# A change to a kernel

A Trainium2 kernel in Tile. Each change is traced through the code before it is run; then its result is given, and at the end why.

## The inputs

From the reference program:

~~~python
D_MODEL = 1024
BATCH = 1
SEQ = 256
DEPTH = 2
HGRN_WIDTH = D_MODEL // 2
HGRN_HEAD_DIM = 128
HGRN_HEADS = HGRN_WIDTH // HGRN_HEAD_DIM
HGRN_CHUNK = 64
HGRN_PROJ = 4 * HGRN_WIDTH
RWKV_WIDTH = D_MODEL // 2
RWKV_HEAD_DIM = 64
RWKV_HEADS = RWKV_WIDTH // RWKV_HEAD_DIM
RWKV_DECAY_LORA = 64
RWKV_AAA_LORA = 64
RWKV_GATE_LORA = 128
RWKV_LN_EPS = 64e-5
RWKV_PROJ = 3 * RWKV_WIDTH + RWKV_DECAY_LORA + RWKV_AAA_LORA + RWKV_GATE_LORA
AR_PROJ = HGRN_PROJ + RWKV_PROJ
ATTN_HEADS = 8
ATTN_HEAD_DIM = D_MODEL // ATTN_HEADS
MOBA_BLOCK = 256
MOBA_TOPK = 3
MOBA_QCHUNK = 64
ROPE_THETA = 10000.0
D_FF = 4 * D_MODEL
PLE_DIM = 256
N_EVEN = (DEPTH + 1) // 2
N_ODD = DEPTH // 2
NORM_EPS = 1e-6
DEPTH_2 = 1
CHUNK = 64
D_MIX = D_MODEL
C_CONV = D_MIX // 4
CONV_WIDTH = 31
N_HEADS = 8
HEAD_DIM = 64
D_ATT = N_HEADS * HEAD_DIM
D_Q_LAT = 256
D_KV_LAT = 128
IDX_HEADS = 8
IDX_DIM = 64
TOPK_MAX = 256
Q_BLOCK = 128
C_POOL = D_MIX // 4
POOL_WINDOWS = (2, 4, 8, 16)
N_GROUPS = 4
def setup_inputs(seed=0):
    out = dict(first_inputs(seed))
    for name, value in second_inputs(seed + 1).items():
        if name != "x":
            out[name + "_2"] = value
    return out
def setup_inputs(seed=0):
    import zlib
    import numpy as np
    out = dict(_drawn_inputs(seed))
    spreads = {}
    factors = {'hgrn_lb': 3.672,
     'hgrn_onorm': 2.802,
     'rwkv_w2': 8.0,
     'rwkv_a2': 3.958,
     'rwkv_kk': 8.0,
     'rwkv_ka': 2.883,
     'rwkv_ln_w': 3.048,
     'rwkv_ln_b': 6.899,
     'q_norm': 8.0,
     'k_norm': 8.0,
     'norm1_g_2': 8.0,
     'conv_b_2': 8.0,
     'conv_ln_g_2': 8.0,
     'conv_ln_b_2': 8.0,
     'q_norm_g_2': 8.0,
     'kv_norm_g_2': 8.0,
     'w_uq_2': 3.973,
     'w_uk_2': 3.839,
     'pool_scale_2': 7.923,
     'norm2_g_2': 6.173,
     'router_g_b_2': 8.0,
     'router_e_b_2': 8.0}
    for name, (base, spread) in spreads.items():
        noise = np.random.default_rng([zlib.crc32(name.encode()), seed]).standard_normal(out[name].shape)
        drawn = base * np.exp(spread * noise) if base else spread * noise
        out[name] = jnp.asarray(drawn.astype(out[name].dtype))
    for name, factor in factors.items():
        out[name] = (out[name] * factor).astype(out[name].dtype)
    return out
~~~

## The kernel

This version passes the check below. Parts that the changes do not touch are left out, as marked.

~~~python
from contextlib import ExitStack, nullcontext
import numpy as np
import concourse.bass as bass
import concourse.tile as tile
# ... lines 5 to 11 stand in the diff
AF = mybir.ActivationFunctionType
ALU = mybir.AluOpType
AX = mybir.AxisListType
PSUM = bass.MemoryType.PSUM
S = 256
D = 1024
KT = 8
# ... lines 19 to 23 left out
KORD = [2, 3, 4, 5, 6, 7, 0, 1]
PLACE = dict(al=0, bd00=1, bd01=2, bd10=3, bd11=4, rh=5, rx=6, vx=7, vt=8, bkt=9, Ekr0=10, Ekr1=11, Ebr0=12, Ebr1=13,
             bon=14, gt=15, hE=16, n1=17, bc=18, hq=1, hv=2, hg=3, xn0=10, xn1=11, lora=12, Lc=13, eL=14, kp=15, yy0=12, yy1=13, oo=1,
# ... lines 27 to 40 left out
def tile_body(ctx, tc, a, out, stop=None, dbg=None):
    nc = tc.nc
    V, A, G, T = nc.vector, nc.scalar, nc.gpsimd, nc.tensor
# ... lines 44 to 50 stand in the diff
    w0 = ctx.enter_context(tc.tile_pool(name="w0", bufs=1))
    pa = ctx.enter_context(tc.tile_pool(name="pa", bufs=4, space=PSUM))
    ppool = []
    def psa():
        return pa.tile([128, 512], F32, name="acc")
# ... lines 56 to 60 left out
        if dbg is not None and name in dbg:
# ... lines 62 to 64 left out
    for tb in range(2):
# ... lines 66 to 77 left out
    def col(name, i=0, n=1):
        o, _ = COLS[name]
        return cols[:, o + i:o + i + n]
    def row_bcast(pool, name, src, n, eng=None, tag=None):
        t = pool.tile([128, n], F32, name=name, tag=tag or name)
        (eng or nc.scalar).dma_start(t, src.partition_broadcast(128))
        return t
    def slab(src, k, n, parts=1):
        t = wpool[-1].tile([128, k, n], F32, name="w", tag=wturn[0], padded_shape=[128, 2048 // n, n])
        wturn.append(wturn.pop(0))
        m = n // parts
# ... lines 89 to 124 stand in the diff
        G.tensor_tensor(outap, outap, mhalf[:, :n], ALU.pow)
    def token_rstd(name, src=None):
        ss = w0.tile([128, 2, 2], F32, name="ss", bufs=2)
        src = x if src is None else src
        rs = keep.tile([128, 2], F32, name=name)
        def part(h):
            for tb in range(2):
                junk = w0.tile([128, 512], BF16, name="junk", bufs=1)
# ... lines 133 to 138 left out
    def full_rstd(name, src=None):
# ... lines 140 to 144 left out
        for k0 in range(0, len(kts), 2):
# ... lines 146 to 153 left out
    def scaled(i, dst, src, s):
        if i % 2:
            A.activation(dst, src, AF.Copy, scale=s)
        else:
            V.tensor_scalar(dst, src, s, None, op0=mult)
    def plain(i, dst, src):
        if i % 2:
            A.copy(dst, src)
# ... lines 162 to 171 stand in the diff
                part(h)
        return xT, half, finish
# ... lines 174 to 184 stand in the diff
        else:
            order = [(h, k0) for h in range(ncol // 512) for k0 in range(0, nkt, 4)]
        for h, k0 in order:
            if first:
                acc = accs[h]
# ... lines 190 to 200 stand in the diff
                    mid()
            if k0 == order[-1][1]:
                for tb in range(2):
                    consume(tb, h, acc[tb])
# ... lines 205 to 209 left out
    def out2(yT):
        acc = [[psa() for tb in range(2)] for h in range(2)]
        def rows(w, h, ks, tbs=range(2)):
# ... lines 213 to 235 stand in the diff
        yield
    cond = keep.tile([128, 8], F32, name="cond")
    mc = keep.tile([128, 3, 4, 4], F32, name="mc")
    mcf = mc.rearrange("p g (s h) i -> p (g s) (h i)", s=2)
    def modulation():
        for g in range(3):
            acc = mp[-1].tile([128, 2048], F32, name="macc")
            for k in range(KT):
                w = wm.tile([128, 2048], F32, name="wm", tag="w")
                with tc.issue_after(last[0].ins):
                    nc.sync.dma_start(w, a["mod_w"][k * 128:(k + 1) * 128, g * 2048:(g + 1) * 2048])
                for q in range(4):
                    ac, wq = acc[:, q * 512:(q + 1) * 512], w[:, q * 512:(q + 1) * 512]
# ... lines 249 to 266 left out
    def mixer0():
        es = ctx.enter_context(ExitStack())
        R = es.enter_context(tc.tile_pool(name="R0", bufs=1))
        RW = es.enter_context(tc.tile_pool(name="R0w", bufs=2))
# ... lines 271 to 279 left out
        def t2(shape, name):
            return RW.tile(shape, F32, name=name, tag="t2", bufs=5)
        dg = R.tile([128, 2, 128], F32, name="dg")
        ss = R.tile([128, 4], F32, name="ss0")
        for tb in range(2):
            junk = wsp[-1].tile([128, D], BF16, name="sq0", tag="s")
            A.activation(junk, x[:, tb, :], AF.Square, accum_out=ss[:, tb:tb + 1])
# ... lines 287 to 293 stand in the diff
        for k0 in range(0, KT, 2):
            p = psb()
            for tb in range(2):
                for i in range(2):
# ... lines 298 to 304 stand in the diff
        omu = R.tile([128, 14], F32, name="omu")
        V.tensor_scalar(omu, col("mu", 0, 14), -1.0, 1.0, op0=mult, op1=add)
        hw0 = R.tile([128, 8], F32, name="hw0")
        V.tensor_scalar(hw0, col("w0", 0, 8), 0.5, None, op0=mult)
        ka2 = R.tile([128, 8], F32, name="ka2")
        V.tensor_scalar(ka2[:, 0:4], col("k_a", 0, 4), 0.5, None, op0=mult)
        V.tensor_scalar(ka2[:, 4:8], col("k_a", 0, 4), -0.5, 1.0, op0=mult, op1=add)
# ... lines 312 to 315 left out
        V.tensor_reduce(lt[:, :, 0:1], lb3, AX.X, amax)
        V.tensor_tensor(lt[:, :, 1:4], lb3, lt[:, :, 0:1].to_broadcast([128, 4, 3]), sub)
# ... lines 318 to 322 left out
        def tick(n=1):
# ... lines 324 to 335 stand in the diff
            e = RW.tile([128, S + 1], F32, name="ext")
# ... lines 337 to 348 stand in the diff
        A.activation(gd, gd, AF.Tanh, scale=0.5)
        V.tensor_scalar(gd, gd, 0.5, 0.5, op0=mult, op1=add)
        la = w0.tile([128, 2, 4, S], F32, name="la", tag="aTh")
        kkx = w0.tile([128, 2, 4, S], F32, name="kkx", tag="aTl")
        ld, ta, kx, kk = la[:, 0], la[:, 1], kkx[:, 0], kkx[:, 1]
        for s, dst in ((0, ld), (1, ta)):
            for j2 in range(2):
                p = psb()
                for i in range(2):
                    j = 2 * j2 + i
                    T.matmul(p[:, i * 256:(i + 1) * 256], lora[:, s, j * 128:(j + 1) * 128], wa, start=True, stop=True)
                    A.activation(dst[:, j, :], p[:, i * 256:(i + 1) * 256], AF.Tanh, scale=0.5,
                                 bias=hw0[:, s * 4 + j:s * 4 + j + 1])
# ... lines 362 to 379 left out
        for j in range(4):
# ... lines 381 to 390 stand in the diff
        L4 = Lc.rearrange("p j (b s t) -> p (j b) s t", b=2, s=2)
        tot = R.tile([128, 8, 2], F32, name="tot")
        V.tensor_copy(tot, L4[:, :, :, 63])
        V.tensor_tensor(L4[:, :, 0, :], L4[:, :, 0, :], tot[:, :, 0:1].to_broadcast([128, 8, 64]), sub)
        V.tensor_tensor(ld, Lc, ld, sub)
# ... lines 396 to 398 left out
        A.activation(Lc, Lc, AF.Exp, scale=-1.0)
# ... lines 400 to 403 left out
        for j2 in range(2):
# ... lines 405 to 420 left out
        V.tensor_scalar(ta, ta, 0.5, 0.5, op0=mult, op1=add)
# ... lines 422 to 425 left out
        for m in range(2):
            for h in range(2):
# ... lines 428 to 431 left out
                V.tensor_tensor(t[s], (ta, kp)[m][s], Lc[s], mult)
# ... lines 433 to 439 stand in the diff
            G.memset(t, 0.0)
# ... lines 441 to 449 left out
        for b in range(2):
            bs = slice(b * 128, b * 128 + 128)
# ... lines 452 to 491 left out
        bon = r4([128, 4, S], "bon")
# ... lines 493 to 562 left out
        def levels():
# ... lines 564 to 585 left out
            for l in range(5, 7):
                for b in range(2):
                    for hh in range(2):
                        g = first(l, b, hh)
                        if last:
                            then(*last)
# ... lines 592 to 598 stand in the diff
        def chain():
            SAs = [t2([128, 512], f"SA{b}") for b in range(2)]
            def inner(b):
                ps = psb()
                for h in range(8):
                    hs = slice(h * 64, h * 64 + 64)
                    T.matmul(ps[:, hs], Tu[:, 8 * b + h, :], X[b][:, hs], start=True, stop=True)
                A.copy(SAs[b], ps)
# ... lines 607 to 614 left out
            for h in range(2):
                hs = slice(h * 64, h * 64 + 64)
# ... lines 617 to 626 left out
            for b in range(2):
# ... lines 628 to 649 left out
                ys.append(y)
                yield
            for b in range(2):
                bs = slice(b * 128, b * 128 + 128)
                p = psb()
                for j in range(4):
# ... lines 656 to 669 stand in the diff
            A.activation(hE[:, j, :], hE[:, j, :], AF.Ln, bias=1.0, scale=lt[:, j, 6:7])
        V.tensor_tensor(n1, hE, n1, sub)
        A.activation(hE, n1, AF.Exp)
        V.tensor_scalar(hE, hE, -0.5, 0.5, op0=mult, op1=add)
# ... lines 674 to 677 left out
        for j2 in range(2):
            def useq(i, p):
# ... lines 680 to 689 stand in the diff
        G.memset(ST, 0.0)
        for l in range(9):
            if l == 0:
                for b in range(2):
                    bs = slice(b * 128, b * 128 + 128)
                    p = psa()
                    for h in range(4):
                        T.matmul(p[:, h * 128:(h + 1) * 128], hE[:, h, bs], q[:, h, bs], start=True, stop=True)
# ... lines 698 to 744 left out
        for b in range(2):
            p = psa()
            for h in range(4):
                hs = slice(h * 128, h * 128 + 128)
# ... lines 749 to 758 left out
        hg = h4([128, 4, S], "hg")
        for j2 in range(2):
            def useg(i, p):
                j = 2 * j2 + i
                th = RW.tile([128, S], F32, name="th")
# ... lines 764 to 780 stand in the diff
        xT, half, finish = xf
# ... lines 782 to 785 left out
        acc = [[psa() for h in range(2)] for tb in range(2)]
# ... lines 787 to 822 stand in the diff
                xs = x[:, tb, h * 512:(h + 1) * 512]
                V.scalar_tensor_tensor(xs, acc[tb][h], rs2[:, tb:tb + 1], xs, op0=mult, op1=add)
        up(0)
        rows = None
        for j in range(32):
# ... lines 828 to 831 left out
            if j == 8:
                rows = ple_rows(l)
# ... lines 834 to 837 left out
        es.close()
        return rows
# ... lines 840 to 848 stand in the diff
        ss = work.tile([128, 2, 2], F32, name="pss")
# ... lines 850 to 861 stand in the diff
        G.tensor_tensor(rh, ss[:, :, 0], ss[:, :, 1], add)
        rsqrt_small(rh, rh, 1.0 / D, EPS)
        G.tensor_scalar(rh, rh, 0.5, None, op0=mult)
        for tb in range(2):
            A.activation(pg[:, tb, :], pg[:, tb, :], AF.Copy, scale=rh[:, tb:tb + 1])
        return pg, rh
    def ple(l, rows, xf, mid):
        pg, rh = rows
        xT, half, _ = xf
        half(1)
        def gate(tb, h, p):
            th = work.tile([128, 512], F32, name="th")
# ... lines 874 to 878 left out
    def attention(oT, xf):
        es = ctx.enter_context(ExitStack())
        R = es.enter_context(tc.tile_pool(name="R1", bufs=1, reuse_waits="tile"))
        RW = es.enter_context(tc.tile_pool(name="R1w", bufs=3, reuse_waits="tile"))
# ... lines 883 to 896 left out
        xT, half, finish = xf
# ... lines 898 to 961 left out
        def probs_turned(h):
            e = state[h]
            p = psb()
            for i, o in enumerate((0, 2, 1)):
                T.transpose(p[:, i * 128:(i + 1) * 128], e[:, o * 128:(o + 1) * 128], ident)
            eT = state[h] = RW.tile([128, 384], F32, name="eT", bufs=8)
            A.copy(eT, p[:, 0:384])
        def values(h):
            hs, eT = slice(h * 128, h * 128 + 128), state[h]
# ... lines 971 to 977 stand in the diff
                for f, h in plan.get(n[0], ()):
# ... lines 979 to 1004 left out
    def second(R, mcf, yT, raw, turned, last_square, ss2, consts):
        es = ctx.enter_context(ExitStack())
        R2 = es.enter_context(tc.tile_pool(name="R2", bufs=1))
        RW = es.enter_context(tc.tile_pool(name="R2w", bufs=2))
        RD = es.enter_context(tc.tile_pool(name="R2d", bufs=3))
        RL = es.enter_context(tc.tile_pool(name="R2l", bufs=1))
        def t2(name, slot):
            return R2.tile([128, 2, 16 + S], F32, name=name, tag=f"t{slot}")
# ... lines 1013 to 1033 left out
        gate1 = R.tile([128, D], F32, name="gate1", tag="gate1")
        raw[:] = turned(0)
        spread(gate1, lambda i: mcf[:, 2, i:i + 1], psa)
        raw[:] += turned(4)
        rsB = t2("rsB", 0)[:, 0, 0:S]
        p = psa()[:, 0:256]
        for tb in range(2):
            last_square(tb)
# ... lines 1042 to 1065 stand in the diff
        proj(1024, lambda i, p: A.copy(av[:, i, :], p))
        def useg(i, p):
            th = RW.tile([128, S], F32, name="cgt")
            A.activation(th, p, AF.Tanh, scale=0.5)
            V.scalar_tensor_tensor(u[:, i, 30:], th, 1.0, av[:, i, :], op0=add, op1=mult)
        proj(1280, useg)
        kib = t2("kib", 1)[:, :, 0:S]
        with tc.issue_after(after.ins):
# ... lines 1074 to 1100 left out
        for tb in range(2):
# ... lines 1102 to 1109 left out
        for tb in range(2):
            T.transpose(p[:, tb * 128:(tb + 1) * 128], ck[:, tb * 128:(tb + 1) * 128], ident)
        ks = R2.tile([128, 4], F32, name="ks")
        for tb in range(2):
# ... lines 1114 to 1116 left out
        for tb in range(2):
# ... lines 1118 to 1121 left out
        for tb in range(2):
# ... lines 1123 to 1156 left out
        for tb in range(2):
            for i in range(2):
                T.matmul(p[:, tb:tb + 1], csq[:, i, tb * 128:(tb + 1) * 128], ones[:, 0:1], start=(i == 0), stop=(i == 1))
        A.copy(rq, p[:, 0:2])
        rsqrt_small(rq, rq, 1.0 / 256, EPS)
        G.tensor_scalar(rq, rq, 0.125, None, op0=mult)
        qT = R2.tile([128, 4, S], F32, name="qT", tag="q")
        for j in range(4):
            p = psb()[:, 0:256]
            mm_feat(p, w_uq, cg, 2, j * 128)
            A.copy(qT[:, j, :], p)
# ... lines 1168 to 1174 stand in the diff
            for b in range(2):
                nk = 128 * (b + 1)
                o = 0 if b == 0 else 128
                p = psa()
                p2 = p[:, 0:2 * nk].rearrange("p (h k) -> p h k", h=2)
                T.matmul(p2, qT[:, j, b * 128:(b + 1) * 128], kbd[j][:, :, 0:nk], start=True, stop=True)
                st = RW.tile([128, 8], F32, name="dst", bufs=4)
                eb = e[:, :, o:o + nk]
# ... lines 1183 to 1195 left out
        def context(j, e):
            po = psb()
            for i in range(2):
                p = psb()
                for n, o in enumerate((0, 1, 2)):
                    T.transpose(p[:, n * 128:(n + 1) * 128], e[:, i, o * 128:(o + 1) * 128], ident)
                eT = RW.tile([128, 384], F32, name="deT")
                plain(i, eT, p[:, 0:384])
                h = 2 * j + i
                ps = po[i * 64:(i + 1) * 64, :]
# ... lines 1206 to 1212 stand in the diff
            G.memset(s2[:, :, 0:16], 0.0)
# ... lines 1214 to 1221 left out
            G.tensor_tensor(pm, pm, pe[:, :, 16:], sub)
        def pooled():
# ... lines 1224 to 1230 stand in the diff
            cv = tcv("cv")
            cv2 = tcv("cv2")[:, 0, :]
            for w in range(31):
                order = tc.issue_after(chosen.ins) if w >= W0 else nullcontext()
                with order:
# ... lines 1236 to 1265 left out
            for tb in range(2):
                V.tensor_scalar(ct[:, tb, :], p[:, tb * 256:(tb + 1) * 256], mv[:, tb, 0:1], mv[:, tb, 2:3], op0=sub, op1=mult)
# ... lines 1268 to 1272 left out
            for i in range(2):
                yh = RW.tile([128, S], F32, name="yh", tag="hf", bufs=4)
# ... lines 1275 to 1282 stand in the diff
        for j in range(4):
            e2 = soft(j + 1) if j < 3 else None
            if j == 2:
                last_product = out2(yT)
            after = context(j, e)
# ... lines 1288 to 1309 left out
        return es, lambda mid: last_product.send((mixres, mid)), rwg
    ahead, loads = [], []
    def fetch(slot, src, n=512):
        t = slot[0].tile([128, 4, 512], F32, name="ew", tag=slot[1])[:, :, 0:n]
# ... lines 1314 to 1320 stand in the diff
            k = i // 8 * 4 + i % 4
            ahead.append(fetch(slot, w[0:4, k * 128:(k + 1) * 128, :]))
# ... lines 1323 to 1347 left out
    def moe(consts, mcf, plg, rstd):
        es = ctx.enter_context(ExitStack())
        R3 = es.enter_context(tc.tile_pool(name="R3", bufs=1))
        RW = es.enter_context(tc.tile_pool(name="R3w", bufs=2))
# ... lines 1352 to 1356 left out
        for tb in range(2):
# ... lines 1358 to 1386 left out
        V.scalar_tensor_tensor(el, oh[0], BIG, el, op0=mult, op1=add)
# ... lines 1388 to 1390 left out
        for dst, e in pairs:
# ... lines 1392 to 1400 left out
        acc = [[psa() for h in range(2)] for tb in range(2)]
# ... lines 1402 to 1405 left out
        slot = R3.tile([128, 2, 2], F32, name="slot")
# ... lines 1407 to 1423 left out
        V.scalar_tensor_tensor(slot4, fl, 992.0, rsel, op0=mult, op1=add)
# ... lines 1425 to 1433 left out
        V.tensor_reduce(cmax[:, 0:1], p[:, 64:96], AX.X, amax)
        def count_rounds():
            V.tensor_tensor(cmax[:, 1:8], cmax[:, 0:1].to_broadcast([128, 7]), thr, ALU.is_gt)
# ... lines 1437 to 1447 stand in the diff
            og = RW.tile([128, 2, 128], F32, name="og", bufs=1)
            if big is None:
# ... lines 1450 to 1452 left out
            for tb, (c0, c1) in enumerate(cc):
                V.tensor_scalar(oo[:, tb, :], iota, c0, rs[:, tb:tb + 1], op0=ALU.is_equal, op1=mult)
# ... lines 1455 to 1490 left out
            for c, n in ((0, 512), (512, 256), (768, 256)) if done else ((0, 512), (512, 512)):
# ... lines 1492 to 1499 left out
                for tb in range(2):
                    T.matmul(acc[tb][c // 512][:, c % 512:c % 512 + n], ogT[:, tb * 128:(tb + 1) * 128], y,
# ... lines 1502 to 1505 left out
        fr = R3.tile([128, 2], F32, name="frs")
# ... lines 1507 to 1513 stand in the diff
            junk = w0.tile([128, 512], BF16, name="junk", bufs=1)[:, 0:n]
            A.activation(junk, part, AF.Square, accum_out=ss[:, k, tb:tb + 1])
            if c + n < D:
                V.tensor_tensor(xf[tb][:, c:c + n], part, fg[:, c:c + n], mult)
                if k == 0:
                    V.tensor_scalar(ss[:, 3, tb:tb + 1], ss[:, 0, tb:tb + 1], 1.0 / D, EPS, op0=mult, op1=add)
                else:
                    V.scalar_tensor_tensor(ss[:, 3, tb:tb + 1], ss[:, k, tb:tb + 1], 1.0 / D, ss[:, 3, tb:tb + 1],
                                           op0=mult, op1=add)
            else:
# ... lines 1524 to 1527 left out
                e1 = A.activation(xf[tb][:, 512:D], xf[tb][:, 512:D], AF.Copy, scale=fr[:, tb:tb + 1])
                ends[:] = [e0, e1]
                for hs, eng in ((slice(0, 512), nc.sync), (slice(512, D), nc.scalar)):
                    eng.dma_start(out[tb * 128:(tb + 1) * 128, hs], xf[tb][:, hs])
        fg = None
        sg = R3.tile([128, 4], F32, name="sg")
        for g in range(8):
# ... lines 1535 to 1541 stand in the diff
            group(sg if g else slot4, a["exp_w1"][es4], a["exp_w3"][es4], a["exp_w2"][es4], acc, False, g == 7,
# ... lines 1543 to 1549 stand in the diff
                for h in range(2):
                    plain(i, sums[:, i, h * 512:(h + 1) * 512], acc[i][h])
        rounds = nc.values_load(cint[0:1, 0:1], min_val=0, max_val=7)
        with tc.If(rounds > 0):
# ... lines 1554 to 1564 left out
            for tb in range(2):
                o = wsp[-1].tile([128, D], F32, name="o", tag="s")
                V.scalar_tensor_tensor(o, sums[:, tb, :], rs4[:, tb:tb + 1], fg, op0=mult, op1=mult)
# ... lines 1568 to 1574 stand in the diff
    e0.close()
    RM = ctx.enter_context(tc.tile_pool(name="RM", bufs=1, reuse_waits="tile"))
    wm = ctx.enter_context(tc.tile_pool(name="wm", bufs=6, reuse_waits="tile"))
    part = modulation()
    xf = x_to_features("xT", col("mlp_norm0", 0, 8), "rsf0")
    dense_tok(aT, KT, a["w_out_ar"], D, residual, mid=lambda: xf[1](0), first=True)
    dump("x1", x)
    xp = x_to_features("aT")
    e1 = ctx.enter_context(ExitStack())
    work = e1.enter_context(tc.tile_pool(name="work1", bufs=2, reuse_waits="tile"))
    rows = ffn(0, 2, xf, lambda: xp[1](0))
    dump("x2", x)
    xa = x_to_features("xT", col("attn_norm1", 0, 8), "rs1")
# ... lines 1588 to 1594 stand in the diff
    es.close()
    e1 = ctx.enter_context(ExitStack())
    work = e1.enter_context(tc.tile_pool(name="work2", bufs=2, reuse_waits="tile"))
    dump("x4", x)
    xq = x_to_features("aT")
    rows = ffn(1, 3, xg, lambda: xq[1](0))
# ... lines 1601 to 1610 left out
    def turned(k0):
        res = []
        for k in range(k0, k0 + 4, 2):
# ... lines 1614 to 1617 left out
            res += [p[:, 0:256], p[:, 256:512]]
        return res
    def both():
        for tb in range(2):
            mean_square(ss2, tb, 0, 512, 0)
    ple(1, rows, xq, both)
# ... lines 1624 to 1631 stand in the diff
    rs3 = keep.tile([128, 2], F32, name="rs3")
# ... lines 1633 to 1640 left out
    def turn(tb, k0, n, copy):
# ... lines 1642 to 1648 left out
        for tb in range(2):
# ... lines 1650 to 1666 left out
    we = ctx.enter_context(tc.tile_pool(name="we", bufs=1, reuse_waits="tile"))
    wl = ctx.enter_context(tc.tile_pool(name="wl", bufs=1, reuse_waits="tile"))
# ... lines 1669 to 1755 left out
~~~

## The check

Each version is built for the chip and then run in the instruction-level simulator with its race detector on. The run must end, and the outputs must be finite and agree with the reference within bounds. A version can fail by a data race, a semaphore race, a deadlock, NaN or inf, wrong values, a read of memory that it has not written, or a refusal by the build. The simulator fills memory that was never written with NaN and refuses most reads of bytes that still belong to an earlier tile. Tile gives a tile its slot at its first write; tiles of one tag take their slots in the order in which the code first writes them, while other ready work may be reordered; a deadlock over slots is found when the kernel is built.

## Change 1, to the kernel above

~~~diff
--- before.py
+++ after.py
@@ -5,7 +5,6 @@
 from concourse import mybir
 from concourse._compat import with_exitstack
 F32 = mybir.dt.float32
-F32R = mybir.dt.float32r
 U8 = mybir.dt.uint8
 BF16 = mybir.dt.bfloat16
 I32 = mybir.dt.int32
@@ -44,7 +43,7 @@
     mult, add, sub, amax = ALU.mult, ALU.add, ALU.subtract, ALU.max
     const = ctx.enter_context(tc.tile_pool(name="const", bufs=1))
     keep = ctx.enter_context(tc.tile_pool(name="keep", bufs=1))
-    wpool, wturn = [], ["w0", "w1", "w2"]
+    wpool, wturn = [], ["w0", "w1", "w2", "w3", "w4", "w5"]
     wsp = []
     mp = []
     last = [None]
@@ -89,36 +88,14 @@
         for c in range(0, n, m):
             last[0] = nc.sync.dma_start(t[:, :, c:c + m], src[:, c:c + m].rearrange("(k p) n -> p k n", p=128))
         return t
-    def split_tile(src, k, n, eng=None):
-        t = wsp[-1].tile([128, 2, k, n], F32R, name="s", tag="s", padded_shape=[128, 2, 1024 // n, n])
-        hi, lo = t[:, 0], t[:, 1]
-        A.copy(hi, src)
-        (eng or V).tensor_tensor(lo, src, hi, sub)
-        return hi, lo
-    def split_rows(src, k, n, eng=None):
+    def weight_rows(src, k, n):
         t = slab(src, k, n)
-        kk = max(1, k // 2)
-        res = []
-        for k0 in range(0, k, kk):
-            hi, lo = split_tile(t[:, k0:k0 + kk, :], kk, n, eng)
-            res += [(hi[:, i, :], lo[:, i, :]) for i in range(kk)]
-        return res
-    def split_cols(src, n, eng=None):
+        return [t[:, i, :] for i in range(k)]
+    def weight_cols(src, n):
         t = slab(src, KT, n)
-        return [split_tile(t[:, :, c:c + 128], KT, 128, eng) for c in range(0, n, 128)]
-    def mm3(p, lhs, rhs, start, stop):
-        T.matmul(p, lhs[0], rhs[0], start=start, stop=False)
-        T.matmul(p, lhs[1], rhs[0], start=False, stop=False)
-        T.matmul(p, lhs[0], rhs[1], start=False, stop=stop)
-    def split(dst, i, src, scale=None, bias=None):
-        if scale is None:
-            A.copy(dst[0], src)
-            V.tensor_tensor(dst[1], src, dst[0], sub)
-        else:
-            A.activation(dst[0], src, AF.Copy, scale=scale)
-            V.scalar_tensor_tensor(dst[1], src, scale, dst[0], op0=mult, op1=sub)
-    def pair(name):
-        return (w0.tile([128, KT, S], F32R, name=name + "h"), w0.tile([128, KT, S], F32R, name=name + "l"))
+        return [t[:, :, c:c + 128] for c in range(0, n, 128)]
+    def wide(name):
+        return w0.tile([128, KT, S], F32, name=name + "h")
     def rsqrt_small(outap, inap, scale, eps):
         n = inap.shape[-1]
         G.tensor_scalar(outap, inap, scale, eps, op0=mult, op1=add)
@@ -162,10 +139,13 @@
         else:
             V.tensor_copy(dst, src)
     def x_to_features(tag, gain=None, name=None):
-        xT = pair(tag)
+        xT = wide(tag)
         part, finish = token_rstd(name) if name else (None, None)
         def ev(kt, p):
-            split((xT[0][:, kt, :], xT[1][:, kt, :]), kt, p, None if gain is None else gain[:, kt:kt + 1])
+            if gain is None:
+                plain(kt, xT[:, kt, :], p)
+            else:
+                scaled(kt, xT[:, kt, :], p, gain[:, kt:kt + 1])
         def half(h):
             transpose_tokens(lambda tb, kt: x[:, tb, kt * 128:(kt + 1) * 128], xT, list(range(4 * h, 4 * h + 4)), ev)
             if part:
@@ -174,11 +154,8 @@
     def mm_feat(p, w, act, nk, col0, m=128):
         for k in range(nk):
             T.matmul(p, w[:, k, col0:col0 + m], act[:, k, :], start=(k == 0), stop=(k == nk - 1))
-    def mm_feat3(p, w, act, nk):
-        for k in range(nk):
-            mm3(p, (w[0][:, k, :], w[1][:, k, :]), (act[0][:, k, :], act[1][:, k, :]), k == 0, k == nk - 1)
     def dense_tok(act, nkt, src, ncol, consume, steps=None, mid=None, first=False):
-        ak = act if callable(act) else lambda i, k, t: act[i][:, k, t]
+        ak = act if callable(act) else lambda k, t: act[:, k, t]
         if first:
             accs = [[psa(), psa()] for h in range(2)]
             order = [(0, 4), (1, 4), (0, 0), (1, 0)]
@@ -190,11 +167,11 @@
             elif k0 == 0:
                 acc = [psa(), psa()]
             if 1:
-                w = split_rows(src[k0 * 128:(k0 + 4) * 128, h * 512:(h + 1) * 512], 4, 512)
+                w = weight_rows(src[k0 * 128:(k0 + 4) * 128, h * 512:(h + 1) * 512], 4, 512)
                 for k in range(k0, k0 + 4):
                     for tb in range(2):
                         ts = slice(tb * 128, tb * 128 + 128)
-                        mm3(acc[tb], (ak(0, k, ts), ak(1, k, ts)), w[k - k0], k == order[0][1], k == order[-1][1] + 3)
+                        T.matmul(acc[tb], ak(k, ts), w[k - k0], start=(k == order[0][1]), stop=(k == order[-1][1] + 3))
                     if steps:
                         steps()
                 if mid and not first and h and k0 == 0:
@@ -213,23 +190,19 @@
             for tb in tbs:
                 ts = slice(tb * 128, tb * 128 + 128)
                 for k in ks:
-                    mm3(acc[h][tb], (yT[0][:, KORD[k], ts], yT[1][:, KORD[k], ts]), w[k % 2], k == 0, k == KT - 1)
+                    T.matmul(acc[h][tb], yT[:, KORD[k], ts], w[:, k % 2, h * 512:(h + 1) * 512], start=(k == 0), stop=(k == KT - 1))
         for k0 in range(0, KT, 2):
             with tc.issue_after(loads[-1].ins) if k0 > 2 else nullcontext():
                 t = slab(a["w_out2"][k0 * 128:(k0 + 2) * 128, :], 2, D)
-            w = []
-            for h in range(2):
-                hi, lo = split_tile(t[:, :, h * 512:(h + 1) * 512], 2, 512, (None, None, None, G, None, None, None, None)[k0 + h])
-                w.append([(hi[:, i, :], lo[:, i, :]) for i in range(2)])
             if k0 < 6:
                 for k in (k0, k0 + 1):
                     for h in range(2):
-                        rows(w[h], h, [k])
+                        rows(t, h, [k])
                     yield
         consume, mid = yield
         for h in range(2):
             for tb in range(2):
-                rows(w[h], h, (6, 7), [tb])
+                rows(t, h, (6, 7), [tb])
                 consume(tb, h, acc[h][tb])
                 if h and not tb:
                     mid()
@@ -287,7 +260,7 @@
         rsqrt_small(ss[:, 2:4], ss[:, 0:2], 1.0 / D, EPS)
         for tb in range(2):
             V.tensor_scalar(dg[:, tb, :], tshift[:, 0, :], col("pidx"), ss[:, 2 + tb:3 + tb], op0=ALU.is_equal, op1=mult)
-        hT = pair("xT")
+        hT = wide("xT")
         p = psb()
         for i in range(12):
             T.matmul(p[:, 0:128], ones.to_broadcast([128, 128]), ones.to_broadcast([128, 128]), start=True, stop=True)
@@ -298,7 +271,7 @@
                     T.matmul(p[:, i * 256 + tb * 128:i * 256 + tb * 128 + 128], x[:, tb, (k0 + i) * 128:(k0 + i + 1) * 128],
                              dg[:, tb, :], start=True, stop=True)
             for i in range(2):
-                split((hT[0][:, k0 + i, :], hT[1][:, k0 + i, :]), 0, p[:, i * 256:(i + 1) * 256], col("attn_norm0", k0 + i))
+                scaled(i, hT[:, k0 + i, :], p[:, i * 256:(i + 1) * 256], col("attn_norm0", k0 + i))
         A.activation(cond, col("c", 0, 8), AF.Tanh, scale=0.5)
         V.scalar_tensor_tensor(cond, cond, 1.0, col("c", 0, 8), op0=add, op1=mult)
         V.tensor_scalar(cond, cond, 0.5, None, op0=mult)
@@ -324,12 +297,11 @@
             for _ in range(n):
                 while fills and next(fills[0], fills) is fills:
                     fills.pop(0)
-        def proj(c0, use, eng=(None, None), steps=0):
+        def proj(c0, use, steps=0):
             t = slab(a["w_in_ar"][:, c0:c0 + 256], KT, 256, 2 if c0 == 3584 else 1)
             for i in range(2):
-                w = split_tile(t[:, :, i * 128:(i + 1) * 128], KT, 128, eng[i])
                 p = psa()[:, 0:256]
-                mm_feat3(p, w, hT, KT)
+                mm_feat(p, t, hT, KT, i * 128)
                 use(i, p)
                 tick(steps)
         def shifted(dst, p, t):
@@ -337,12 +309,11 @@
             G.memset(e[:, 0:1], 0.0)
             A.activation(e[:, 1:S + 1], p, AF.Copy, scale=col("mu", t))
             V.scalar_tensor_tensor(dst, p, omu[:, t:t + 1], e[:, 0:S], op0=mult, op1=add)
-        VG = (None, G)
         wa = R.tile([128, S], F32, name="wa")
         gd = R.tile([128, S], F32, name="gd")
         lora = r4([128, 2, 512], "lora")
         g2w = R.tile([128, 512], F32, name="g2w")
-        proj(3584, lambda i, p: shifted((wa, gd)[i], p, i), (None, G))
+        proj(3584, lambda i, p: shifted((wa, gd)[i], p, i))
         nc.sync.dma_start(lora, a["lora"].rearrange("p (s n) -> p s n", s=2))
         nc.sync.dma_start(g2w, a["rwkv_g2"])
         A.activation(wa[0:64, :], wa[0:64, :], AF.Tanh)
@@ -381,10 +352,10 @@
             V.tensor_scalar(rk64[:, j, :], ones64, col("r_k", j), None, op0=mult)
         V.tensor_scalar(ld, ld, -0.5 * DECAY, -0.5 * DECAY, op0=mult, op1=add)
         for j2 in range(2):
-            proj(2560 + 256 * j2, lambda i, p: shifted(kx[:, 2 * j2 + i, :], p, 2 + 2 * j2 + i), VG)
+            proj(2560 + 256 * j2, lambda i, p: shifted(kx[:, 2 * j2 + i, :], p, 2 + 2 * j2 + i))
         rx = r4([128, 4, S], "rx")
         for j2 in range(2):
-            proj(2048 + 256 * j2, lambda i, p: shifted(rx[:, 2 * j2 + i, :], p, 6 + 2 * j2 + i), VG)
+            proj(2048 + 256 * j2, lambda i, p: shifted(rx[:, 2 * j2 + i, :], p, 6 + 2 * j2 + i))
         Lc = r4([128, 4, S], "Lc")
         for j in range(4):
             V.tensor_tensor_scan(Lc[:, j, :], scan0, ld[:, j, :], 0.0, mult, add)
@@ -433,7 +404,7 @@
                 bd.append(t)
         vx = r4([128, 4, S], "vx")
         for j2 in range(2):
-            proj(3072 + 256 * j2, lambda i, p: shifted(vx[:, 2 * j2 + i, :], p, 10 + 2 * j2 + i), VG)
+            proj(3072 + 256 * j2, lambda i, p: shifted(vx[:, 2 * j2 + i, :], p, 10 + 2 * j2 + i))
         El, Tu = big(w0, "aTh", "El"), big(w0, "aTl", "Tu")
         Ql = big(wsp[-1], "s", "Ql")
         for t in (Ql, Tu):
@@ -592,7 +563,7 @@
                         last = g
                         yield
             then(*last)
-        aR = w0.tile([128, 2, 4, S], F32R, name="aR", tag="aTh")
+        aR = w0.tile([128, 4, S], F32, name="aR", tag="aTh")
         Sbd = R.tile([128, 4, 128], F32, name="Sbd")
         G.memset(Sbd[0:64, :, 64:128], 0.0)
         G.memset(Sbd[64:128, :, 0:64], 0.0)
@@ -656,14 +627,13 @@
                     T.transpose(p[:, j * 128:(j + 1) * 128], ys[b][:, j * 128:(j + 1) * 128], ident)
                 z = t2([128, 4, 128], "z")
                 V.tensor_tensor(z, p.rearrange("p (j t) -> p j t", j=4), gt[:, :, bs], mult)
-                V.tensor_tensor(z, z, bon[:, :, bs], add)
-                split((aR[:, 0, :, bs], aR[:, 1, :, bs]), 0, z)
+                V.tensor_tensor(aR[:, :, bs], z, bon[:, :, bs], add)
                 yield
         fills += [mixed(pairs(), inverse()), levels()]
         hE = h4([128, 4, S], "hE")
         n1 = h4([128, 4, S], "n1")
         for j2 in range(2):
-            proj(512 + 256 * j2, lambda i, p: V.tensor_scalar(hE[:, 2 * j2 + i, :], p, -80.0, None, op0=amax), VG, 3)
+            proj(512 + 256 * j2, lambda i, p: V.tensor_scalar(hE[:, 2 * j2 + i, :], p, -80.0, None, op0=amax), 3)
         A.activation(hE, hE, AF.Exp, scale=-1.0)
         A.activation(n1, hE, AF.Ln, bias=1.0)
         for j in range(4):
@@ -680,10 +650,10 @@
                 th = RW.tile([128, S], F32, name="th")
                 A.activation(th, p, AF.Tanh, scale=0.5)
                 V.scalar_tensor_tensor(q[:, 2 * j2 + i, :], th, 1.0, p, op0=add, op1=mult)
-            proj(256 * j2, useq, VG, 2)
+            proj(256 * j2, useq, 2)
         hv = h4([128, 2, 512], "hv")
         dense_tok(hT, KT, a["w_in_ar"][:, 1024:1536], 512, lambda tb, h, p: A.copy(hv[:, tb, :], p), steps=lambda: tick(1))
-        aH = w0.tile([128, 2, 4, S], F32R, name="aH", tag="aTl")
+        aH = w0.tile([128, 4, S], F32, name="aH", tag="aTl")
         zz = wsp[-1].tile([128, 2, 4, S], F32, name="zz", tag="s")
         zs = [zz[:, 0], zz[:, 1], r4([128, 4, S], "z2"), r4([128, 4, S], "z3")]
         ST, STx = r4([128, 2, 4, 128], "ST"), r4([128, 4, 128], "STx")
@@ -764,17 +734,15 @@
                 A.activation(th, p, AF.Tanh, scale=0.5)
                 V.scalar_tensor_tensor(th, th, 1.0, p, op0=add, op1=mult)
                 A.activation(hg[:, j, :], th, AF.Copy, scale=hon[:, j:j + 1])
-            proj(1536 + 256 * j2, useg, VG, (2,2)[j2])
+            proj(1536 + 256 * j2, useg, (2,2)[j2])
         for b in range(2):
             bs = slice(b * 128, b * 128 + 128)
             p = psa()
             for j in range(4):
                 T.transpose(p[:, j * 128:(j + 1) * 128], oo[:, b, j * 128:(j + 1) * 128], ident)
-            z = t2([128, 4, 128], "hz")
-            V.tensor_tensor(z, p.rearrange("p (j t) -> p j t", j=4), hg[:, :, bs], mult)
-            split((aH[:, 0, :, bs], aH[:, 1, :, bs]), 0, z)
+            V.tensor_tensor(aH[:, :, bs], p.rearrange("p (j t) -> p j t", j=4), hg[:, :, bs], mult)
         tick(100)
-        return lambda i, k, t: (aH, aR)[k // 4][:, i, k % 4, t], es
+        return lambda k, t: (aH, aR)[k // 4][:, k % 4, t], es
     def ffn(l, every, xf, mid):
         es = ExitStack()
         mp.append(es.enter_context(tc.tile_pool(name="mp", bufs=1, reuse_waits="tile")))
@@ -787,36 +755,30 @@
         wu, wd, us = {}, {}, {}
         def up(j):
             if j % 2 == 0:
-                for i, w in enumerate(split_cols(a["w_up"][l][:, j * 128:(j + 2) * 128], 256)):
+                for i, w in enumerate(weight_cols(a["w_up"][l][:, j * 128:(j + 2) * 128], 256)):
                     wu[j + i] = w
             p = psb()[:, 0:256]
-            mm_feat3(p, wu.pop(j), xT, KT)
+            mm_feat(p, wu.pop(j), xT, KT, 0)
             r = work.tile([128, S], F32, name="relu")
             A.activation(r, p, AF.Relu)
-            u = work.tile([128, S], F32, name="u")
-            uh = work.tile([128, S], F32R, name="uh", bufs=5)
-            ul = work.tile([128, S], F32R, name="ul", bufs=5)
-            V.scalar_tensor_tensor(u, p, 0.0, r, op0=amax, op1=mult)
-            A.copy(uh, u)
-            G.tensor_tensor(ul, u, uh, sub)
-            us[j] = uh, ul
+            us[j] = work.tile([128, S], F32, name="u", bufs=5)
+            V.scalar_tensor_tensor(us[j], p, 0.0, r, op0=amax, op1=mult)
         def down(j):
             if j % 2 == 0:
-                for i, w in enumerate(split_rows(a["w_down"][l][j * 128:(j + 2) * 128, :], 2, 1024)):
+                for i, w in enumerate(weight_rows(a["w_down"][l][j * 128:(j + 2) * 128, :], 2, 1024)):
                     wd[j + i] = w
-            w, (uh, ul) = wd.pop(j), us.pop(j)
+            w, u = wd.pop(j), us.pop(j)
             for tb in range(2):
                 ts = slice(tb * 128, tb * 128 + 128)
                 for h in range(2):
                     hs = slice(h * 512, h * 512 + 512)
-                    mm3(acc[tb][h], (uh[:, ts], ul[:, ts]), (w[0][:, hs], w[1][:, hs]), j == 0, j == 31)
+                    T.matmul(acc[tb][h], u[:, ts], w[:, hs], start=(j == 0), stop=False)
         def finish_half(h):
-            w = split_rows(a["w_down"][l][28 * 128:32 * 128, h * 512:(h + 1) * 512], 4, 512)
+            w = weight_rows(a["w_down"][l][28 * 128:32 * 128, h * 512:(h + 1) * 512], 4, 512)
             for j in range(28, 32):
-                uh, ul = us[j]
                 for tb in range(2):
                     ts = slice(tb * 128, tb * 128 + 128)
-                    mm3(acc[tb][h], (uh[:, ts], ul[:, ts]), w[j - 28], False, j == 31)
+                    T.matmul(acc[tb][h], us[j][:, ts], w[j - 28], start=False, stop=(j == 31))
                 if h and j == 29:
                     mid()
             for tb in range(2):
@@ -840,9 +802,6 @@
     def ple_rows(l):
         pT = work.tile([128, 2, S], F32, name="pT")
         nc.sync.dma_start(pT, a["pT"][l].rearrange("(k p) t -> p k t", p=128))
-        pR = work.tile([128, 2, 2, S], F32R, name="pR", bufs=1)
-        A.copy(pR[:, 0], pT)
-        V.tensor_tensor(pR[:, 1], pT, pR[:, 0], sub)
         gr = work.tile([128, D], F32, name="rowb", bufs=1)
         nc.sync.dma_start(gr, a["ple_norm"][l].partition_broadcast(128))
         pg = work.tile([128, 2, D], F32, name="pg", bufs=1)
@@ -850,12 +809,11 @@
         rh = keep.tile([128, 2], F32, name=f"rh{l}")
         w = slab(a["ple_proj"][l], 2, D)
         for h in range(2):
-            hi, lo = split_tile(w[:, :, h * 512:(h + 1) * 512], 2, 512)
             for tb in range(2):
                 p = psb()
                 ts = slice(tb * 128, tb * 128 + 128)
                 for k in range(2):
-                    mm3(p, (pR[:, 0, k, ts], pR[:, 1, k, ts]), (hi[:, k, :], lo[:, k, :]), k == 0, k == 1)
+                    T.matmul(p, pT[:, k, ts], w[:, k, h * 512:(h + 1) * 512], start=(k == 0), stop=(k == 1))
                 junk = work.tile([128, 512], BF16, name="junk2")
                 A.activation(junk, p, AF.Square, accum_out=ss[:, tb, h:h + 1])
                 V.tensor_tensor(pg[:, tb, h * 512:(h + 1) * 512], p, gr[:, h * 512:(h + 1) * 512], mult)
@@ -971,7 +929,7 @@
             p = psb()
             T.matmul(p[:, 0:256], v[:, 0, hs], eT[:, 0:256], start=True, stop=True)
             T.matmul(p[:, 128:256], v[:, 1, hs], eT[:, 256:384], start=False, stop=True, skip_group_check=True)
-            split((oT[0][:, h, :], oT[1][:, h, :]), h, p[:, 0:256])
+            plain(h, oT[:, h, :], p[:, 0:256])
         def at_steps(plan):
             n = [0]
             def hook():
@@ -1042,24 +1000,19 @@
             after = G.tensor_tensor(ss2[:, tb, 2:3], ss2[:, tb, 3:4], mhalf[:, 0:1], ALU.pow)
             T.matmul(p[:, tb * 128:(tb + 1) * 128], ss2[:, tb, 2:3].to_broadcast([128, 128]), ident, start=True, stop=True)
         A.copy(rsB, p)
-        hT = pair("xT")
+        hT = wide("xT")
         for kt in range(KT):
             t = RW.tile([128, S], F32, name="hf", bufs=4)
             V.scalar_tensor_tensor(t, raw[kt], gs[:, kt:kt + 1], rsB, op0=mult, op1=mult)
-            if kt in (3, 5, 7,):
-                A.activation(t, t, AF.Identity, bias=mcf[:, 0, kt:kt + 1])
-                V.tensor_copy(hT[0][:, kt, :], t)
+            if kt in (3, 5, 7):
+                V.tensor_scalar(hT[:, kt, :], t, mcf[:, 0, kt:kt + 1], None, op0=add)
             else:
-                A.activation(hT[0][:, kt, :], t, AF.Identity, bias=mcf[:, 0, kt:kt + 1])
-            if kt in (3, 5, 7,):
-                after = G.tensor_tensor(hT[1][:, kt, :], t, hT[0][:, kt, :], sub)
-            else:
-                V.scalar_tensor_tensor(hT[1][:, kt, :], t, mcf[:, 0, kt:kt + 1], hT[0][:, kt, :], op0=add, op1=sub)
-        def proj(c0, use, eng=None):
-            w = split_cols(a["w_z"][:, c0:c0 + 256], 256, eng)
+                A.activation(hT[:, kt, :], t, AF.Identity, bias=mcf[:, 0, kt:kt + 1])
+        def proj(c0, use):
+            w = weight_cols(a["w_z"][:, c0:c0 + 256], 256)
             for i in range(2):
                 p = psa()[:, 0:256]
-                mm_feat3(p, w[i], hT, KT)
+                mm_feat(p, w[i], hT, KT, 0)
                 use(i, p)
         G.memset(u[:, :, 0:30], 0.0)
         av = tcv("av")
@@ -1168,7 +1121,7 @@
         pe = t2("pe", 3)
         s2, s4 = t2("s2", 1), t2("s4", 2)
         G.memset(pe[:, :, 0:16], 0.0)
-        proj(1536, lambda i, p: A.copy(pe[:, i, 16:], p), G)
+        proj(1536, lambda i, p: A.copy(pe[:, i, 16:], p))
         prefetch()
         def soft(j):
             e = RD.tile([128, 2, 384], F32, name="de", tag="de")
@@ -1206,7 +1159,7 @@
                 T.matmul(ps[:, 0:256], vv[:, 0, h * 64:(h + 1) * 64], eT[:, 0:256], start=True, stop=True)
                 after = T.matmul(ps[:, 128:256], vv[:, 1, h * 64:(h + 1) * 64], eT[:, 256:384], start=False, stop=True,
                                  skip_group_check=True)
-            split((yT[0][:, 2 + j, :], yT[1][:, 2 + j, :]), j, po[:, 0:256])
+            plain(j, yT[:, 2 + j, :], po[:, 0:256])
             return after
         pm = s2[:, :, 16:]
         def pool_mean():
@@ -1224,7 +1177,7 @@
             for i in range(2):
                 p = psb()
                 T.matmul(p[:, 0:256], pool_w[:, i, :], pm[:, i, :], start=True, stop=True)
-                split((yT[0][:, 6 + i, :], yT[1][:, 6 + i, :]), i, p[:, 0:256], col("pool_scale", i))
+                scaled(i, yT[:, 6 + i, :], p[:, 0:256], col("pool_scale", i))
         def convolved():
             ckh = R2.tile([128, 2, 31], F32, name="ckh")
             V.tensor_scalar(ckh, col("conv_k", 0, 62).rearrange("p (i w) -> p i w", i=2), 0.5, None, op0=mult)
@@ -1275,8 +1228,7 @@
                 th = RW.tile([128, S], F32, name="cgt")
                 V.tensor_scalar(yh, p[:, i * 256:(i + 1) * 256], hln[:, i:i + 1], hln[:, 2 + i:3 + i], op0=mult, op1=add)
                 A.activation(th, yh, AF.Tanh)
-                V.scalar_tensor_tensor(yh, th, 1.0, yh, op0=add, op1=mult)
-                split((yT[0][:, i, :], yT[1][:, i, :]), i, yh)
+                V.scalar_tensor_tensor(yT[:, i, :], th, 1.0, yh, op0=add, op1=mult)
             yield
         conv = convolved()
         e = soft(0)
@@ -1314,7 +1266,7 @@
         loads.append(nc.sync.dma_start(t, src.rearrange("e p n -> p e n")))
         return t
     def first_slots():
-        return [(wm, "w")] * 6 + [(wpool[-1], "w0"), (wq, "w"), (wq, "w"), (w0, "xTl")]
+        return [(wm, "w")] * 6 + [(wpool[-1], "w0"), (wpool[-1], "w1"), (w0, "aTl"), (wq, "w"), (wq, "w")]
     def prefetch():
         for i, slot in enumerate(first_slots()):
             w = a["exp_w3" if i // 4 % 2 else "exp_w1"]
@@ -1437,11 +1389,10 @@
             V.tensor_reduce(cmax[:, 8:9], cmax[:, 1:8], AX.X, add)
             V.tensor_copy(cint, cmax[:, 8:9])
             V.tensor_scalar(more, slot4, -1024.0, None, op0=add)
-        slots = first_slots() + [(we, "w0"), (we, "w1"), (we, "w2"), (we, "w3"), (we, "w4"), (wpool[-1], "w2"), (wpool[-1], "w1"), (wsp[-1], "s"), (wsp[-1], "s"), (wsp[-1], "s"), (wsp[-1], "s"), (w0, "aTh"), (w0, "aTl"), (w0, "xTh"), (wl, "w")]
-        turn = [0]
+        slots = first_slots() + [(we, "w0"), (we, "w1"), (we, "w2"), (we, "w3"), (we, "w4"), (wpool[-1], "w2"), (wpool[-1], "w3"), (wpool[-1], "w4"), (wpool[-1], "w5"), (wsp[-1], "s"), (wsp[-1], "s"), (w0, "aTh"), (w0, "xTh"), (wl, "w")]
         def expert(src, n=512):
-            slot = slots[turn[0] % len(slots)]
-            turn[0] += 1
+            slot = slots.pop(0)
+            slots.append(slot)
             return ahead.pop(0) if ahead else fetch(slot, src, n)
         def group(sl, w1, w3, w2, acc, first, last, done=None, big=None):
             oo = RW.tile([128, 2, 128], F32, name="oo", bufs=1)
@@ -1507,7 +1458,9 @@
         xf, parts, ends = [], [0, 0], []
         def done(tb, c, n):
             if not xf:
-                xf[:] = [wsp[-1].tile([128, D], F32, name="xf", tag="s") for i in range(2)]
+                pool, tag = slots.pop(0)
+                both = pool.tile([128, 2, D], F32, name="xf", tag=tag)
+                xf[:] = [both[:, i, :] for i in range(2)]
             k = parts[tb]
             parts[tb] += 1
             part = acc[tb][c // 512][:, c % 512:c % 512 + n]
@@ -1535,7 +1488,7 @@
             if g:
                 V.tensor_tensor(sg, slot4, gbase[:, 4 * g:4 * g + 4], sub)
             if g == 7:
-                pool, tag = slots.pop()
+                pool, tag = slots.pop(0)
                 fg = pool.tile([128, 2 * D], F32, name="fg", tag=tag)[:, 0:D]
                 spread(fg, lambda i: col("final_g", i))
             es4 = slice(4 * g, 4 * g + 4)
@@ -1543,7 +1496,7 @@
                   done if g == 7 else None, None if g else scratch)
             if g == 0:
                 count_rounds()
-        pool, tag = slots.pop()
+        pool, tag = slots.pop(0)
         sums = pool.tile([128, 2, D], F32, name="sums", tag=tag)
         for i in range(2):
             with tc.issue_after(ends[i].ins):
@@ -1568,7 +1521,7 @@
                 nc.sync.dma_start(out[tb * 128:(tb + 1) * 128, :], o)
         es.close()
     wpool.append(ctx.enter_context(tc.tile_pool(name="wp", bufs=1)))
-    wsp.append(ctx.enter_context(tc.tile_pool(name="ws", bufs=4)))
+    wsp.append(ctx.enter_context(tc.tile_pool(name="ws", bufs=2)))
     ppool[:] = [ctx.enter_context(tc.tile_pool(name="pb", bufs=3, space=PSUM)),
                 ctx.enter_context(tc.tile_pool(name="pf", bufs=1, space=PSUM))]
     aT, e0 = mixer0()
@@ -1588,7 +1541,7 @@
     ple(0, rows, xp, lambda: xa[1](0))
     dump("x3", x)
     e1.close()
-    oT = pair("aT")
+    oT = wide("aT")
     es, hook = attention(oT, xa)
     xg = x_to_features("xT", col("mlp_norm1", 0, 8), "rsf1")
     dense_tok(oT, KT, a["w_o"], D, residual, steps=hook, mid=lambda: xg[1](0))
@@ -1624,8 +1577,8 @@
     dump("x5", x)
     e1.close()
     consts = moe_constants(ctx.enter_context(tc.tile_pool(name="RC", bufs=1, reuse_waits="tile")))
-    yT = pair("aT")
-    wturn[:] = ["w1", "w2"]
+    yT = wide("aT")
+    wturn[:] = ["w2", "w3", "w4", "w5"]
     wq = ctx.enter_context(tc.tile_pool(name="wq", bufs=2, reuse_waits="tile"))
     es, finish, rwg = second(RM, mcf, yT, raw, turned, lambda tb: mean_square(ss2, tb, 512, 512, 1), ss2, consts)
     xT = w0.tile([128, KT, S], F32, name="xT3", tag="xTh")
~~~

### Trace

1. The diff, in order.
- The F32R name goes; `wturn` grows to w0..w5; the split and mm3 helpers become `weight_rows`, `weight_cols` and `wide`.
- `x_to_features`, `dense_tok` and `out2` use one F32 tile and one matmul per product.
- mixer0: hT is one tile; `proj` multiplies straight from the slab; aR and aH become `[128, 4, S]`, tags aTh and aTl.
- ffn: `u` gets bufs=5; `down` has `stop=False`. `ple_rows` uses pT directly.
- Attention and the second mixer write oT, hT and yT with `plain`, `scaled` or one instruction.
- MoE: eleven first slots with (w0, "aTl") and w1; rotation by pop and append; xf, fg and sums take `slots.pop(0)`.
- ws has 2 bufs; the late `wturn` is w2..w5.

2. Space. Each slab is 2048 × 4 = 8192 bytes per partition. wp grows by 3 × 8192 = 24576; ws shrinks by 2 × 8192 = 16384; the printed users of xTl are gone, 8192. The net is 0. In ffn, uh and ul (10 × 1 KiB) go and `u` gains 3 KiB; pR (4 KiB) goes. The balance does not grow, unless an unprinted line still holds xTl.

3. Are indices right where the pair became one tile? `ak = lambda k, t: act[:, k, t]`, and mixer0 returns `(aH, aR)[k // 4][:, k % 4, t]`. With `first=True` the order is (0,4),(1,4),(0,0),(1,0): k=4 starts on aR index 0, k=7 is aR index 3, k=0 is aH index 0, and k=3 stops, since `order[-1][1] + 3` is 3. Both banks of each h get one start and one stop. A `weight_cols` entry is `[128, 8, 128]`, read as `w[:, k, 0:128]`; `proj` uses the whole slab with `i * 128`, so columns 0:128 and 128:256. These agree.

4. Does the accumulation in ffn still begin and end once per bank? `down` has `start=(j == 0)`, `stop=False`; `finish_half` runs j = 28..31 with start False and stop at 31. The Trainium skill's PSUM page says the first matmul clears the bits and the last flag has no effect, so the sum depends only on the start at j=0 in each of the four banks. `finish_half` reads `us[28]`..`us[31]` without popping, four live `u` tiles in five slots, the same number that uh and ul had. The calls for the loop's tail are left out; the four `finish_half` reads need those entries and the dictionary keeps them. The fp32 output of 512 columns is 2 KiB, one bank.

5. Slabs now live until their matmuls rather than until a split. Can a slot be overwritten or waited on in a cycle? In ffn, up(0) takes one slab; then a wd slab and the next wu slab are alive, and `ple_rows` adds one: three of six. In `dense_tok` each slab is used before the next is asked for. In the second mixer with four tags, `out2` takes k0=0, 2, 4, each consumed before its second yield, and k0=6 kept until the send. Its last tile is read as `w[:, k % 2, ...]` for k=6, 7, giving 0 and 1. No later printed slab comes while it is held, so no cycle.

6. `out2` reads `yT[:, KORD[k], ts]`: k=0,1 read features 2 and 3, written by context(0) and context(1) through `plain(j, yT[:, 2 + j, :], ...)` before the generator is made at j == 2. Features 6, 7 come from `scaled(i, yT[:, 6 + i, :])`, and 0, 1 from the convolution's `scalar_tensor_tensor`. All eight are written under the new name. The advance lines are left out but unchanged.

7. The ws tag has two slots. Printed users: two sq0 junk tiles, Ql, zz, then expert weights and `o`. The junk tiles end with their activation; Ql and zz take one slot each. Split tiles, which took most requests, are gone. `o` is asked for twice within the If, and each ends with its store. This needs step 9 to show that fg and sums are not both sitting in "s".

8. Are aTl, w0 and w1 free when `prefetch` writes them? aTl last held aH, read by the first `dense_tok` in mixer0's successor; `wide("aT")` now names only aTh. Slabs stopped using w0 and w1 at `wturn[:] = ["w2", ...]`, before `second`. Entry i=10 fetches `exp_w1` with k = 10//8*4 + 2 = 6, continuing 4, 5. `expert` pops `ahead` eleven times while the rotation advances by eleven, so data and slots agree.

9. Rotation: eleven first slots and fourteen more make 25, index 20 and 21 being "s", 23 xTh, as xTh was at 23 before. Group's fetch lines are mostly left out; taking eight k-tiles for w1, eight for w3 and four per 512 columns of w2 gives 24 per group. After groups 0..6, 168 mod 25 = 18: fg takes wp w4. In group 7, twenty fetches follow on the 24 left (19..24, 0..13), so xf takes index 14, we w3. Eight more (15, 16, 17, 19..23) leave index 24, wl, for sums. None lands in "s", so `o` has both slots. A popped entry never comes back, so later expert fetches cannot ask for the slot of fg or sums. All three are 8 KiB shapes in 8 KiB slots.

10. `after` in the second mixer used to end as a GpSimd subtraction; it now stays the `G.tensor_tensor(ss2[:, tb, 2:3], ...)` of the loop above. It is defined, and on the same engine, so `issue_after(after.ins)` orders the block's instructions on that engine behind an earlier one.

11. Operands. `A.copy` and `V.tensor_copy` from PSUM to SBUF are legal for both. `V.tensor_tensor(aH[:, :, bs], p..., hg...)` has one PSUM input. No GpSimd instruction gains a PSUM operand. The two `scaled` readers in mixer0 share a bank on Vector and Scalar; the PSUM page calls simultaneous reads a collision, and Tile's bank tracking serialises such a pair.

12. aH's first write still precedes `tick(100)`, while Tu shares aTl. The tick counts in `proj` are kept (3, 2, 2) and `dense_tok` still ticks per k, so the writing order is the earlier one; only the split instructions between have gone.

13. Values. Each product formerly made of three F32R matmuls is a single F32 matmul over the same operands, so no low-order term is lost.

14. Weighing: the riskiest new accesses are the popped slots for fg, xf and sums; `slots.pop(0)` takes the oldest entry, whose weights belong to an earlier use, and removes it from the rotation. What remains is unprinted use of removed names or of xTl. The forecast is a pass.

Verdict before the run: it passes the check (chance of passing: 82 in 100).

### Result

The version passed the check. It also gave the right result on a Trainium2 chip.

## Why change 1 passed

A near version deadlocked:

~~~text
DeadlockException: Deadlock detected!
Tile ew_6665 (needed by I-6666, InstDMACopy from kernel.py::1266) is waiting for a slot of tag 's' of pool 'ws' (bufs=2); all of that tag's slots are held by xf_6653, xf_6654.
If the tiles on a line above must be live at the same time, raise bufs= for their tag or give some of them another tag.
  line 1704, in kernel: with _tile.TileContext(nc) as tc:
~~~

From that version to this one:

~~~diff
--- before.py
+++ after.py
@@ -1391,8 +1391,7 @@
             V.tensor_scalar(more, slot4, -1024.0, None, op0=add)
         slots = first_slots() + [(we, "w0"), (we, "w1"), (we, "w2"), (we, "w3"), (we, "w4"), (wpool[-1], "w2"), (wpool[-1], "w3"), (wpool[-1], "w4"), (wpool[-1], "w5"), (wsp[-1], "s"), (wsp[-1], "s"), (w0, "aTh"), (w0, "xTh"), (wl, "w")]
-        turn = [0]
         def expert(src, n=512):
-            slot = slots[turn[0] % len(slots)]
-            turn[0] += 1
+            slot = slots.pop(0)
+            slots.append(slot)
             return ahead.pop(0) if ahead else fetch(slot, src, n)
         def group(sl, w1, w3, w2, acc, first, last, done=None, big=None):
@@ -1460,5 +1459,7 @@
         def done(tb, c, n):
             if not xf:
-                xf[:] = [wsp[-1].tile([128, D], F32, name="xf", tag="s") for i in range(2)]
+                pool, tag = slots.pop(0)
+                both = pool.tile([128, 2, D], F32, name="xf", tag=tag)
+                xf[:] = [both[:, i, :] for i in range(2)]
             k = parts[tb]
             parts[tb] += 1
@@ -1488,5 +1489,5 @@
                 V.tensor_tensor(sg, slot4, gbase[:, 4 * g:4 * g + 4], sub)
             if g == 7:
-                pool, tag = slots.pop()
+                pool, tag = slots.pop(0)
                 fg = pool.tile([128, 2 * D], F32, name="fg", tag=tag)[:, 0:D]
                 spread(fg, lambda i: col("final_g", i))
@@ -1496,5 +1497,5 @@
             if g == 0:
                 count_rounds()
-        pool, tag = slots.pop()
+        pool, tag = slots.pop(0)
         sums = pool.tile([128, 2, D], F32, name="sums", tag=tag)
         for i in range(2):
~~~

The easiest place to break was the last expert group, where `xf` must stay live until the output while `expert` still asks for slots.

The near version wrote `xf` as two tiles with `tag="s"`, in a pool of `bufs=2`, and left both `(wsp[-1], "s")` entries in the list that `slots[turn[0] % len(slots)]` walks. The message names this: `ew_6665` waits for a slot of tag 's', "all of that tag's slots are held by xf_6653, xf_6654". Those tiles are read again in the final pieces, whose products need the waiting weights, so neither side can move.

The count fits. With 24 fetches a group (partly left out) and `wl` popped for `fg`, 168 mod 24 = 0. The 20 fetches before the first `done` use entries 0 to 19, and the next is entry 20, an "s".

Here `slots.pop(0)` takes one 8 KiB entry out of the rotation, and `both` holds both halves of `xf` in it. `slots.append(slot)` returns only entries that `expert` took. No later fetch can therefore ask for a slot that `xf` or `fg` holds. The rule, one holder per slot until its tile is released, comes from the message.

The trace in hindsight. Step 9 decided it: it follows the rotation of 25 entries, finds `fg` at index 18 (`w4`), `xf` at 14 (`we`, `w3`) and `sums` at 24 (`wl`), and closes with "A popped entry never comes back". Those numbers recount.

Its 24 fetches a group rested on left-out lines; the near version's message agrees with that count, since the same count puts the first fetch after `xf` on an "s" entry there.

Step 4's loop tail, step 6's advance lines and step 7's size of `Ql` also rested on left-out lines. The pass settles the slots, the space and the removed names. The chip result is reported separately.

To carry over. When a pool's `bufs` shrinks and a long-lived tile borrows a slot from a rotating list, check that its entry leaves the rotation before the next fetch can ask for that tag.
